# A change to a kernel

A Trainium2 kernel in Tile for eight cores. Each change is traced through the code before it is run; then its result is given, and at the end why.

## The inputs

From the reference program:

~~~python
D_MODEL = 1024
BATCH = 1
SEQ = 128
DEPTH = 1
DEC_BATCH = 1
DEC_SEQ = 512
PAST_LEN = 128
GRID_W = 64
FFT_GROUPS = 4
FFT_GC = 128
FFT_W = FFT_GROUPS * FFT_GC
SGU_GROUPS = 4
SGU_GC = 128
SGU_W = SGU_GROUPS * SGU_GC
SGU_CHUNK = 128
GLA_H = 4
GLA_DK = 128
GLA_DV = 256
GLA_LR = 16
GLA_GATE_NORM = 16.0
GLA_CHUNK = 64
D_FF = 2816
N_BRANCH = 3
N_ADA = 6
LN_EPS = 1e-5
SPLITS = [FFT_W, SGU_W, SGU_W, GLA_H * GLA_DK, GLA_H * GLA_DK, GLA_H * GLA_DV, GLA_H * GLA_DV, 2 * GLA_LR, N_BRANCH * D_MODEL]
D_IN = sum(SPLITS)
kernel_name = "hybrid_fourier_sgu_gla_diffusion_step"
_first_inputs = setup_float32
_narrow_inputs = setup_float32
~~~

The reference program's inputs, by name, type and shape, before any split over the cores:

~~~text
x_prompt: bfloat16 [1, 128, 1024]
x_sample: bfloat16 [1, 512, 1024]
state_gla: bfloat16 [1, 1, 2, 4, 128, 256]
c: bfloat16 [1, 1024]
c_ctx: bfloat16 [1024]
w_in: bfloat16 [1, 1024, 7712]
b_merge: bfloat16 [1, 3, 1024]
w_fft_out: bfloat16 [1, 512, 1024]
sgu_g: bfloat16 [1, 512]
sgu_ws: bfloat16 [1, 4, 128, 128]
sgu_b: bfloat16 [1, 4, 128]
w_sgu_out: bfloat16 [1, 512, 1024]
gla_w2: bfloat16 [1, 2, 16, 512]
gla_b: bfloat16 [1, 2, 512]
gla_norm_g: bfloat16 [1, 256]
w_gla_out: bfloat16 [1, 1024, 1024]
w_o: bfloat16 [1, 1024, 1024]
ln1_g: bfloat16 [1, 1024]
ln1_b: bfloat16 [1, 1024]
w_ada: bfloat16 [1, 1024, 6144]
b_ada: bfloat16 [1, 6144]
w_up: bfloat16 [1, 1024, 5632]
w_dw: bfloat16 [1, 3, 3, 2816]
b_dw: bfloat16 [1, 2816]
w_down: bfloat16 [1, 2816, 1024]
ln2_g: bfloat16 [1, 1024]
ln2_b: bfloat16 [1, 1024]
~~~

## The kernel

This version passes the check below. Parts that the changes do not touch are left out, as marked.

~~~python
import numpy as np
import concourse.bass as bass
from concourse import mybir
ALL = ("core_a", "core_b", "hbm")
PAIR = ("core_a", "core_b")
G8 = [list(range(8))]
BF = mybir.dt.bfloat16
F32 = mybir.dt.float32
A = mybir.AluOpType
ACT = mybir.ActivationFunctionType
EPS = 1e-5
ALPHA = 2.0 ** 0.25
I32 = mybir.dt.int32
def input_shard_spec():
    return {
        "sgu_ws": (None, PAIR, None, None),
        "sgu_b": (None, PAIR, None),
        "sgu_g": (None, ALL),
        "gla_w2": (None, None, None, PAIR),
        "gla_b": (None, None, PAIR),
        "gla_norm_g": (None, "hbm"),
        "state_gla": (None, None, None, PAIR, None, "hbm"),
# ... lines 23 to 66 left out
def kernel(tc, ins, outs):
# ... lines 68 to 70 left out
    class Ordered:
        def __init__(self, eng):
            self.eng = eng
        def __getattr__(self, name):
            f = getattr(self.eng, name)
            def call(*a, **k):
                return tc.keep_in_program_order(f(*a, **k))
            return call
    v_, s_, g_, t_ = [Ordered(e) for e in (nc.vector, nc.scalar, nc.gpsimd, nc.tensor)]
# ... lines 80 to 85 left out
    oh_d = nc.inline_tensor(oh_np.astype(b16), name="c_oh")
    xp = ins["x_prompt"]
    xs = ins["x_sample"]
    w_in = ins["w_in"]
    w_ada = ins["w_ada"]
    with tc.sbuf_pool(name="sb", bufs=1) as sb, tc.psum_pool(name="ps", bufs=1) as ps:
        share = dict(
            xt="R10a", rsv="R10a", xn="R10b", ocr="R10b", yr="R10b", hT="R10c", part="R10c",
            dft="R8a", dg="R8a", afr="R5c", h2r0="R5c", ubr="R5d", h2r1="R5d",
            eP0="E0", gel0="E0", eP1="E1", gel1="E1", eN0="E2", gel2="E2", eN1="E3", act0="E3", qT="E4", act1="E4", kT="E5", act2="E5", sm0="sm0", tr="E8", ors="E8", rc="E9", mT="E9", fT="E6", afs="E6", o2="E7", ubs="E7",
            w_g0="R2h", w_os0="R2h", w_g1="R2i", w_os1="R2i", w_r="R2j", gb10="R2j", w_f="R2k", gb11="R2k",
            ada1="R4a", ap_="R4a",
            W0="R5a", x1="R5a", W1="R5b", tt="R5b",
            w_q="R2a", xn2="R2a", w_k="R2b", yo="R2b", m1="R2c", rg="R2d", m2="R2d",
            sp="R2e", m3="R2e", junk="R2f", xlo="R2f", S0="R2g", xhi="R2g",
        )
        def T(shape, dt, name):
            return sb.tile(shape, dt, name=name, tag=share.get(name, name))
        def big(name):
            return ps.tile([128, 1024], F32, tag="big", bufs=2, name=name)
        def sm(name, dt=F32):
            return ps.tile([128, 512] if dt == F32 else [128, 1024], dt, tag="sm", bufs=4, name=name)
        pid = nc.sync.partition_id()
        pair = pid // 2
        half = pid % 2
        def act(out, in_, func, **k):
            return s_.activation(out, in_, func, **k)
        flight = []
        def nosync(r, prev):
            tc.add_manual_dep(r.ins, prev.ins.name, mybir.DependencyInfo(mybir.DependencyClass.NoSync, mybir.DependencyReason.DATA), reason="order")
            return r
        def ld(dst, src, after=None):
            r = nc.sync.dma_start(out=dst, in_=src)
            n = dst.dtype_size() if hasattr(dst, "dtype_size") else 2
            row = dst.shape[-1] * n
            tot = n
            for e in dst.shape:
                tot *= e
            est = tot / (330.0 if row >= 512 else 180.0) / 1000.0
            dep, ahead = None, 0.0
            for prev, e in reversed(flight):
                if ahead >= 3.6:
                    dep = prev
                    break
                ahead += e
            for d in (dep, after):
                if d is not None:
                    tc.add_manual_dep(
                        r.ins, d.ins.name,
                        mybir.DependencyInfo(mybir.DependencyClass.Sync, mybir.DependencyReason.DATA), reason="load order")
            flight.append((r, est))
            return r
        def wcols(dst, w, col, n, k0=0, k1=8):
            ld(dst, w[0, 128 * k0:128 * k1, bass.ds(col, n)].rearrange("(k p) c -> p k c", p=128))
        crow = T([16, 128], BF, "crow")
        nc.scalar.dma_start(out=crow[0:8, :], in_=ins["c"][0, :].rearrange("(k p) -> k p", p=128))
        nc.scalar.dma_start(out=crow[8:16, :], in_=ins["c_ctx"][:].rearrange("(k p) -> k p", p=128))
        cst = T([128, 8, 128], BF, "cst")
        nc.scalar.dma_start(out=cst[:], in_=cc_d[:, :, :])
        ident = cst[:, 0, :]
        ada1 = T([128, 8, 256], BF, "ada1")
        nc.sync.dma_start(out=ada1[:], in_=w_ada[0, :, bass.ds(pid * 256, 256)].rearrange("(k p) c -> p k c", p=128))
        brow = T([6, 128], BF, "brow")
        xt = T([128, 5, 1024], BF, "xt")
        for i in range(5):
            src = xs[0, 128 * i:128 * i + 128, :] if i < 4 else xp[0, :, :]
            (nc.scalar if i % 2 else nc.sync).dma_start(out=xt[:, i, :], in_=src)
        nc.sync.dma_start(out=brow[0:2, :], in_=ins["b_ada"][0, bass.ds(pid * 256, 256)].rearrange("(q p) -> q p", p=128))
        nc.sync.dma_start(out=brow[2:6, :], in_=ins["b_ada"][0, bass.ds(pid * 512 + 2048, 512)].rearrange("(q p) -> q p", p=128))
        vrow = T([4, 128], BF, "vrow")
        nc.gpsimd.dma_start(out=vrow[0:3, :], in_=ins["b_merge"][0, :, :])
        nc.gpsimd.dma_start(out=vrow[3:4, :], in_=ins["gla_norm_g"][:, :])
        w_ulr = T([128, 8, 96], BF, "w_ulr")
        ld(w_ulr[:, :, 64:96], w_in[0, :, 4608:4640].rearrange("(k p) c -> p k c", p=128))
        wcols(w_ulr[:, :, 0:64], w_in, pid * 64 + 512, 64)
        w2t = T([128, 256], BF, "w2t")
        g_.memset(w2t[64:128, :], 0.0)
        nc.gpsimd.dma_start(out=w2t[64:80, 0:128], in_=ins["gla_w2"][0, 0, :, :])
        nc.gpsimd.dma_start(out=w2t[80:96, 128:256], in_=ins["gla_w2"][0, 1, :, :])
        nc.gpsimd.dma_start(out=w2t[96:97, :], in_=ins["gla_b"][0, :, :].rearrange("(o d) k -> o (d k)", o=1))
        w_k = T([128, 8, 128], BF, "w_k")
        wcols(w_k[:], w_in, pair * 128 + 2048, 128)
        w_vv = T([128, 8, 192], BF, "w_vv")
        wcols(w_vv[:, :, 64:192], w_in, pid * 128 + 2560, 128)
# ... lines 170 to 176 left out
        w_f = T([128, 8, 128], BF, "w_f")
# ... lines 178 to 180 left out
        wsg = T([128, 128], BF, "wsg")
# ... lines 182 to 190 left out
        wdr = T([10, 352], BF, "wdr")
# ... lines 192 to 208 left out
        for nm, t, j in (("w_sgu_out", w_so, 4), ("w_fft_out", w_fo, 4), ("w_gla_out", w_go, 8)):
# ... lines 210 to 215 left out
        CT = (128, 128, 96)
# ... lines 217 to 221 left out
        v_.memset(mhalf[:], -0.5)
        def rsqrt_act(dst, var):
            act(dst, var, ACT.Abs_reciprocal_sqrt, bias=eps_t[0:var.shape[0], :])
        def rsqrt_pool(dst, src, pre=1.0):
            v_.tensor_scalar(dst, src, pre, EPS, A.mult, A.add)
            g_.tensor_tensor(dst, dst, mhalf[:, 0:dst.shape[1]], A.pow)
        def wide(name, use_big=False):
            if use_big:
                return [(big(name), 0, 640)]
            return [(sm(name + "a"), 0, 512), (sm(name + "b"), 512, 640)]
        def part_of(p, a, b):
            for t, c0, c1 in p:
                if c0 <= a and b <= c1:
                    return t[:, a - c0:b - c0]
            raise AssertionError
        def each(p, f):
            for t, c0, c1 in p:
                f(t[:, 0:c1 - c0], slice(c0, c1))
        def send(col, d, s, sem, **kw):
            inc = col.remote_dma_broadcast_einops(d, s, remote_sem=sem, **kw)
            tc.keep_in_program_order(col.last_trigger)
            return inc
        def exchange(pairs, stream=None, **kw):
            with tc.collective(replica_groups=G8, shared_outs=[d for d, _ in pairs], sems=len(pairs), stream=stream) as col:
                for (d, s), sem in zip(pairs, col.sems):
                    inc = send(col, d, s, sem, **kw)
                    col.wait_inc(sem, inc, acquire=[d])
        ce = T([16, 128], F32, "ce")
        act(ce[:], crow[:], ACT.Tanh, scale=0.5)
# ... lines 251 to 262 left out
        def mods_mm(adat, nq, name):
            pm = sm("pm_" + name)
            pmv = pm[:, 0:2 * nq].rearrange("p (q c) -> p q c", c=2)
            for q in range(nq):
                for k in range(8):
                    t_.matmul(pmv[:, q, :], lhsT=adat[:, k, 128 * q:128 * q + 128], rhs=cview[:, k, :], start=(k == 0), stop=(k == 7))
            return pmv
        def mods_add(pmv, nq, boff, name):
            mo = T([128, nq, 2], F32, "mo_" + name)
            v_.tensor_tensor(mo[:], pmv, bT[:, boff:boff + nq].unsqueeze(2).to_broadcast([128, nq, 2]), A.add)
            return mo
# ... lines 274 to 278 left out
        sm0 = T([128, 2], F32, "sm0")
        junk = T([128, 1024], BF, "junk")
        def stat0(i):
            for h in range(2):
                v_.bn_stats(st0[:, i, h, :], xt[:, i, 512 * h:512 * h + 512])
            v_.bn_aggr(mv0[:, i, :], st0[:, i].rearrange("p a b -> p (a b)"))
# ... lines 285 to 287 left out
        vecT = T([128, 4], F32, "vecT")
# ... lines 289 to 297 left out
        def neg(i):
            v_.scalar_tensor_tensor(nb0[:, i:i + 1], mv0[:, i, 0:1], -1.0, rs0[:, i:i + 1], A.mult, A.mult)
        def norm_act(i):
            act(xn[:, i, :], xt[:, i, :], ACT.Identity, scale=rs0[:, i:i + 1], bias=nb0[:, i:i + 1])
        def norm_dve(i):
            v_.tensor_scalar(xn[:, i, :], xt[:, i, :], mv0[:, i, 0:1], rs0[:, i:i + 1], A.subtract, A.mult)
# ... lines 304 to 322 left out
        v_.tensor_scalar_add(sc1[:], rm1[:, 8:16, :], 1.0)
        def pmm(p, w, n, k0, k1):
            for k in range(k0, k1):
                for a, b in ((0, 512), (512, 640)):
                    t_.matmul(part_of(p, a, b)[0:n, :], lhsT=w[:, k, :], rhs=hT[:, k, a:b], start=(k == 0), stop=(k == 7))
        def proj(name, w, n=128, use_big=False):
            p = wide(name, use_big)
            pmm(p, w, n, 0, 8)
            return p
        def busy(n):
            pw_ = sm("pw_")
            for _ in range(n):
                t_.matmul(pw_[:, 0:512], lhsT=ident, rhs=cst[:, 0:4, :].rearrange("p a b -> p (a b)"), start=True, stop=True)
# ... lines 336 to 351 left out
        v_.tensor_copy(ul[0:96, :], p_u[0:96, 0:640])
        kT = T([128, 640], BF, "kT")
        v_.tensor_copy(kT[:], p_k[:, 0:640])
        vvg = T([128, 5, 192], BF, "vvg")
        vv = vvg[:, :, 64:192]
        def vproj(b):
            p_v = sm("p_v%d" % b)
            n = 2 if b < 2 else 1
            for i in range(2 * b, 2 * b + n):
                for k in range(8):
                    t_.matmul(p_v[:, 192 * (i % 2):192 * (i % 2) + 192], lhsT=hT[:, k, 128 * i:128 * i + 128], rhs=w_vv[:, k, :], start=(k == 0), stop=(k == 7))
            v_.tensor_copy(vvg[:, 2 * b:2 * b + n, :], p_v[:, 0:192 * n].rearrange("p (t f) -> p t f", f=192))
        vproj(0)
        sp = T([128, 5, 256], BF, "sp")
        pz = big("pz")
        pz4 = sm("pz4")
        for i in range(5):
            o = pz[:, 256 * i:256 * i + 256] if i < 4 else pz4[:, 0:256]
            t_.matmul(o, lhsT=ul[64:97, 128 * i:128 * i + 128], rhs=w2t[64:97, :], start=True, stop=True)
        act(sp[:, 0:4, :], pz[:].rearrange("p (i f) -> p i f", i=4), ACT.Softplus, scale=-1.0)
        act(sp[:, 4, :], pz4[:, 0:256], ACT.Softplus, scale=-1.0)
        vproj(1)
        pG, eN, eP, dec, kg = [], [], [], [], []
        for d in range(2):
            pG.append(big("pG%d" % d))
            for i in range(5):
                t_.matmul(pG[d][:, 128 * i:128 * i + 128], lhsT=sp[:, i, 128 * d:128 * d + 128], rhs=cst[:, 1 + d, :], start=True, stop=True)
            eN.append(T([128, 640], BF, "eN%d" % d))
            eP.append(T([128, 640], BF, "eP%d" % d))
# ... lines 381 to 400 left out
        qT = T([128, 640], BF, "qT")
        each(p_q, lambda p, sl: act(qT[:, sl], p, ACT.Copy, scale=128.0 ** -0.5))
        S = [T([128, 10, 128], BF, "S%d" % d) for d in range(2)]
        W = [T([128, 10, 128], F32, "W%d" % d) for d in range(2)]
# ... lines 405 to 419 left out
        def state(d, c, pc):
            if d == 0:
                act(S[d][:, c, :], W[d][:, pc, :], ACT.Copy, scale=dec[d][:, pc:pc + 1])
            else:
                g_.tensor_scalar(S[d][:, c, :], W[d][:, pc, :], dec[d][:, pc:pc + 1], 0.0, A.mult, A.add)
        def scan(n):
            for d in range(2):
                c = n if d == 0 else 7 - n
                o = 512 * (c % 2) + 128 * (c // 2)
                u = pU[d][:, o:o + 128]
                if n == 0:
                    v_.tensor_tensor(W[d][:, c, :], u, s0[:, d, :], A.add)
                else:
                    pc = c - 1 if d == 0 else c + 1
                    state(d, c, pc)
                    v_.scalar_tensor_tensor(W[d][:, c, :], W[d][:, pc, :], dec[d][:, pc:pc + 1], u, A.mult, A.add)
        p_r = proj("p_r", w_r)
        for n in range(3):
            scan(n)
        tr = T([128, 640], BF, "tr")
        rc = T([128, 640], BF, "rc")
        rg = T([128, 640], F32, "rg")
        each(p_r, lambda p, sl: act(tr[:, sl], p, ACT.Tanh, scale=0.5))
        each(p_r, lambda p, sl: act(rc[:, sl], p, ACT.Copy))
        p_f = proj("p_f", w_f)
        qg, am = [], []
        for d in range(2):
            qg.append(T([128, 640], BF, "qg%d" % d))
            v_.tensor_mul(qg[d][:], qT[:], eP[d][:])
        def intra(d):
            pA = wide("pA%d" % d)
            for i in range(5):
                sl = slice(128 * i, 128 * i + 128)
                t_.matmul(part_of(pA, 128 * i, 128 * i + 128), lhsT=kg[d][:, sl], rhs=qg[d][:, sl], start=True, stop=True)
            return pA
        def mask(d, pA):
            a_ = T([128, 640], BF, "am%d" % d)
            each(pA, lambda p, sl: v_.tensor_tensor(
                a_[:, sl].rearrange("p (i c) -> p i c", c=128), p.rearrange("p (i c) -> p i c", c=128),
                cst[:, 3 + d, :].unsqueeze(1).to_broadcast([128, (sl.stop - sl.start) // 128, 128]), A.mult))
            am.append(a_)
        pA0 = intra(0)
        for n in range(3, 5):
            scan(n)
        fT = T([128, 640], BF, "fT")
        each(p_f, lambda p, sl: act(fT[:, sl], p, ACT.Copy))
        pA1 = intra(1)
        for n in range(5, 8):
            scan(n)
        mask(0, pA0)
        mask(1, pA1)
        for d in range(2):
            state(d, 9 if d == 0 else 8, 8 if d == 0 else 9)
        v_.scalar_tensor_tensor(rg[:], tr[:], 1.0, rc[:], A.add, A.mult)
        p_o = big("p_o")
        for i in range(5):
            sl = slice(128 * i, 128 * i + 128)
            mm = [(vv[:, i, :], am[0][:, sl], sl), (vv[:, i, :], am[1][:, sl], sl)]
            for c in (2 * i, 2 * i + 1):
                cl = slice(64 * c, 64 * c + 64)
                for d in range(2):
                    first = (c == (0 if d == 0 else 7)) if c < 8 else (c == (8 if d == 0 else 9))
                    if first and c >= 8:
                        continue
                    lt = s0[:, d, :] if first else S[d][:, c, :]
                    mm.append((lt, qg[d][:, cl], cl))
            for n, (lt, rh, osl) in enumerate(mm):
                t_.matmul(p_o[:, osl], lhsT=lt, rhs=rh, start=(n == 0), stop=(n == len(mm) - 1), skip_group_check=True)
        ocs = T([128, 640], BF, "ocs")
        CUT = ((0, 384), (384, 640))
        for c0, c1 in CUT:
            v_.scalar_tensor_tensor(ocs[:, c0:c1], p_o[:, c0:c1], vecT[:, 3:4], rg[:, c0:c1], A.mult, A.mult)
        o2 = T([128, 640], BF, "o2")
        act(o2[:], p_o[:, 0:640], ACT.Square)
        ocr = T([128, 8, 640], BF, "ocr")
        exchange([(ocr[:, :, c0:c1], ocs[:, c0:c1]) for c0, c1 in CUT], "o", repeat="R (p m) f -> S (R p) m f", sizes=dict(m=8))
        vg = T([128, 5, 64], F32, "vg")
        uT = T([64, 640], BF, "uT")
        act(vg[:], vvg[:, :, 0:64], ACT.Gelu_apprx_tanh)
        act(uT[:], ul[0:64, :], ACT.Gelu_apprx_tanh)
        p_p = big("p_p")
        for i in range(5):
            t_.matmul(p_p[:, 128 * i:128 * i + 128], lhsT=fT[:, 128 * i:128 * i + 128], rhs=cst2[:], start=True, stop=True)
        fp = T([128, 5, 128], BF, "fp")
        act(fp[:], p_p[:, 0:640].rearrange("p (i c) -> p i c", i=5), ACT.Copy)
        vst = T([128, 5, 6], F32, "vst")
        for i in range(5):
            v_.bn_stats(vst[:, i, :], vg[:, i, :])
        vsr = T([128, 8, 5, 6], F32, "vsr")
        exchange([(vsr[:], vst[:])], "v", repeat="R p a b -> S p R a b")
        for d in range(2):
            b = 9 if d == 0 else 8
            g_.tensor_scalar(fin[:, d, :], W[d][:, b, :], dec[d][:, b:b + 1], 0.0, A.mult, A.add)
        tg = []
        def gate(n):
            p_g = proj("p_g%d" % n, w_g[n])
            t = T([128, 640], BF, "tg%d" % n)
            each(p_g, lambda p, sl: act(t[:, sl], p, ACT.Tanh, scale=0.5, bias=vecT[:, n:n + 1]))
            tg.append(t)
        gate(0)
        p_s = sm("p_s")
        for i in range(5):
            t_.matmul(p_s[:, i:i + 1], lhsT=o2[:, 128 * i:128 * i + 128], rhs=one_t[:], start=True, stop=True)
        sss = T([128, 5], F32, "sss")
        v_.tensor_copy(sss[:], p_s[:, 0:5])
        ssr = T([128, 8, 5], F32, "ssr")
        exchange([(ssr[:], sss[:])], "s", repeat="R p f -> S p R f")
        wsT = T([128, 128], BF, "wsT")
        pw = sm("pw", BF)
        t_.transpose(pw[:, 0:128], wsg[:], ident)
        v_.tensor_copy(wsT[:], pw[:, 0:128])
        wdT = T([128, 3, 10], F32, "wdT")
        pwd = sm("pwd", BF)
        for ct in range(3):
            t_.transpose(pwd[0:CT[ct], 16 * ct:16 * ct + 10], wdr[:, 128 * ct:128 * ct + CT[ct]], ident[0:10, 0:10])
        for ct in range(3):
            v_.tensor_copy(wdT[0:CT[ct], ct, :], pwd[0:CT[ct], 16 * ct:16 * ct + 10])
        p_a = big("p_a")
        for i in range(4):
            for e in range(2):
                t_.matmul(p_a[0:64, 0:512], lhsT=fp[:, i, 64 * e:64 * e + 64], rhs=dft[:, e, i, :], start=(i == 0 and e == 0), stop=(i == 3 and e == 1))
        for e in range(2):
            t_.matmul(p_a[0:64, 512:640], lhsT=fp[:, 4, 64 * e:64 * e + 64], rhs=dfp[:, e, :], start=(e == 0), stop=(e == 1))
        afs = T([64, 640], BF, "afs")
        act(afs[:], p_a[0:64, 0:640], ACT.Copy)
        afr = T([128, 4, 640], BF, "afr")
        exchange([(afr[:], afs[:])], "a", repeat="R (p m) f -> S (R p) m f", sizes=dict(m=4))
        vmv = T([128, 5, 2], F32, "vmv")
        vs2 = T([128, 5, 8, 6], F32, "vs2")
# ... lines 549 to 568 left out
        ubs = T([64, 640], BF, "ubs")
# ... lines 570 to 572 left out
        fir = T([128, 2, 8, 128], BF, "fir")
# ... lines 574 to 578 left out
        act(rst[:].rearrange("p h i -> p (h i)"), s4[:].rearrange("p h i -> p (h i)"), ACT.Abs_reciprocal_sqrt, scale=1.0 / 256, bias=eps_t[:])
        def rowgate_t(n, off, mul):
            gc = T([128, 2, 8], BF, "gc%d" % n)
            v_.tensor_copy(gc[:], rm2[:, off:off + 8, :].rearrange("p k c -> p c k"))
            pg = sm("pgT", BF)
            t_.transpose(pg[0:16, 0:128], gc[:].rearrange("p c k -> p (c k)"), ident)
            gr = T([16, 128], BF, "gr%d" % n)
            v_.tensor_scalar_mul(gr[:], pg[0:16, 0:128], mul)
            return gr
        def rowgate(n, c, gr):
            pb = big("pb%d%d" % (n, c))
            for k in range(8):
                t_.matmul(pb[:, 128 * k:128 * k + 128], lhsT=oh[:, 8 * c + k, :], rhs=gr[:], start=True, stop=True)
            gbt = T([128, 1024], BF, "gb%d%d" % (n, c))
            act(gbt[:], pb[:, :], ACT.Copy)
            return gbt
        def yout(name, w, src, nk, cuts, use_big=False):
            p = wide(name, use_big)
            for a, b in cuts:
                for j in range(nk):
                    t_.matmul(part_of(p, a, b), lhsT=w[:, j, :], rhs=src[:, j, a:b], start=(j == 0), stop=(j == nk - 1))
            return p
        gr1 = rowgate_t(0, 0, 0.5)
        m1 = T([128, 640], F32, "m1")
        m2 = T([128, 640], F32, "m2")
        m3 = T([128, 640], F32, "m3")
        mT = T([128, 640], BF, "mT")
        ya = yout("ya", w_fo, afr, 4, ((0, 512), (512, 640)))
        each(ya, lambda p, sl: v_.scalar_tensor_tensor(m1[:, sl], tg[0][:, sl], 1.0, p, A.add, A.mult))
        gb1 = [rowgate(0, c, gr1) for c in range(2)]
        rsb = T([128, 5, 128], BF, "rsb")
        v_.tensor_copy(
            rsb[:].rearrange("p i (h q) -> p h i q", h=4),
            rst[:].unsqueeze(3).to_broadcast([128, 4, 5, 32]))
        p_b = big("p_b")
        for i in range(5):
            t_.matmul(p_b[:, 128 * i:128 * i + 128], lhsT=rsb[:, i, :], rhs=ident, start=True, stop=True)
        ors = T([128, 640], BF, "ors")
        act(ors[:], p_b[:, 0:640], ACT.Copy)
        yb = yout("yb", w_so, ubr, 4, ((0, 512), (512, 640)))
        c0, c1 = CUT[0]
        mul0 = v_.tensor_tensor(ocr[:, :, c0:c1], ocr[:, :, c0:c1], ors[:, c0:c1].unsqueeze(1).to_broadcast([128, 8, c1 - c0]), A.mult)
        each(yb, lambda p, sl: v_.scalar_tensor_tensor(m2[:, sl], tg[1][:, sl], 1.0, p, A.add, A.mult))
        g_.tensor_tensor(m1[:], m1[:], m2[:], A.add)
        c0, c1 = CUT[1]
        v_.tensor_tensor(ocr[:, :, c0:c1], ocr[:, :, c0:c1], ors[:, c0:c1].unsqueeze(1).to_broadcast([128, 8, c1 - c0]), A.mult)
        yc = wide("yc", True)[0][0]
        for a, b in ((0, 384), (384, 512), (512, 640)):
            for j in range(8):
                t_.matmul(yc[:, a:b], lhsT=w_go[:, j, :], rhs=ocr[:, j, a:b], start=(j == 0), stop=(j == 7))
        w_os = [T([128, 1024], BF, "w_os%d" % c) for c in range(2)]
        for c in range(2):
            v_.tensor_mul(w_os[c][:], w_o[:], gb1[c][:])
        for n, (c0, c1) in enumerate(CUT):
            v_.scalar_tensor_tensor(m3[:, c0:c1], tg[2][:, c0:c1], 1.0, yc[:, c0:c1], A.add, A.mult)
            v_.tensor_tensor(mT[:, c0:c1], m3[:, c0:c1], m1[:, c0:c1], A.add)
        lnv = {}
        for nm in ("ln1_g", "ln1_b", "ln2_g", "ln2_b"):
            lnv[nm] = T([80, 1024], BF, nm)
            ld(lnv[nm][:], ins[nm][0:1, :].to_broadcast([80, 1024]), after=mul0)
        w_ua = T([128, 8, 352], BF, "w_ua")
        w_ug = T([128, 8, 352], BF, "w_ug")
        for w, off in ((w_ua, 0), (w_ug, 2816)):
            for h in range(2):
                wcols(w[:, 4 * h:4 * h + 4, :], ins["w_up"], pid * 352 + off, 352, 4 * h, 4 * h + 4)
        w_dn = T([128, 3, 1024], BF, "w_dn")
        for ct in range(3):
            ld(w_dn[0:CT[ct], ct, :], ins["w_down"][0, 128 * ct:128 * ct + CT[ct], :])
        for d in range(2):
            nc.sync.dma_start(
                out=outs[2][0, 0, d, :, :, :].rearrange("h k v -> k h v"),
                in_=fir[:, d, :, :].rearrange("p (h s) v -> p h (s v)", s=2))
        def rscatter(nm, stream, p, partial, middle):
            part = T([128, 5, 1024], BF, "part")
            rsv = T([128, 5, 1024], BF, "rsv")
            with tc.collective(replica_groups=G8, shared_outs=[rsv[:]], sems=5, stream=stream) as col:
                for i in range(5):
                    if i % 3 < 2 or nm == "p_y":
                        pd = big("pd_%s%d" % (nm, i))
                        pd = [pd[:, 0:512], pd[:, 512:1024]]
                    else:
                        pd = [sm("pd_%s%d%d" % (nm, i, h))[:] for h in range(2)]
                    partial(pd, i)
                    v_.tensor_copy(part[:, i, 0:512], pd[0])
                    act(part[:, i, 512:1024], pd[1], ACT.Copy)
                    inc = send(col, rsv[:, i, :], part[:, i, :], col.sems[i], rearrange="R (S j) n -> S (R j) n", sizes=dict(j=16))
                    col.wait_inc(col.sems[i], inc, acquire=[rsv[:, i, :]])
            middle()
            for i in range(5):
                for h in range(2):
                    t_.matmul(p[h][0:80, :], lhsT=rsel[:, i, :], rhs=rsv[:, i, 512 * h:512 * h + 512], start=False, stop=(i == 4))
            return [t[0:80, :] for t in p]
        def base1(p):
            for h in range(2):
                sl = slice(512 * h, 512 * h + 512)
                t_.matmul(p[h][0:80, :], lhsT=cst[0:80, 6, 0:80], rhs=xo[:, sl], start=True, stop=False)
                t_.matmul(p[h][0:80, :], lhsT=cst[0:80, 7, 0:80], rhs=xo[:, sl], start=False, stop=False)
        def partial1(p, i):
            for h in range(2):
                t_.matmul(p[h], lhsT=mT[:, 128 * i:128 * i + 128], rhs=w_os[i // 4][:, 512 * h:512 * h + 512], start=True, stop=True)
        p_x = [sm("p_x0"), sm("p_x1")]
        base1(p_x)
        gb2 = []
        sc2 = T([128, 8, 2], F32, "sc2")
        def middle1():
            v_.tensor_scalar_add(sc2[:], rm2[:, 16:24, :], 1.0)
            gr2 = rowgate_t(1, 24, 1.0)
            gb2.extend(rowgate(1, c, gr2) for c in range(2))
        p_x = rscatter("p_x", "r", p_x, partial1, middle1)
        dg = T([128, 27, 128], BF, "dg")
        for ct in range(3):
            n = CT[ct]
            for tp in range(9):
                g_.tensor_scalar(dg[0:n, 9 * ct + tp, 0:n], ident[0:n, 0:n], wdT[0:n, ct, tp:tp + 1], 0.0, A.mult, A.add)
        def lnorm(t, name):
            st = T([80, 2, 6], F32, "st_" + name)
            mv = T([80, 2], F32, "mv_" + name)
            rs = T([80, 1], F32, "rs_" + name)
            for h in range(2):
                v_.bn_stats(st[:, h, :], t[h])
            v_.bn_aggr(mv[:], st[:].rearrange("p a b -> p (a b)"))
            rsqrt_act(rs[:], mv[:, 1:2])
            return mv, rs
        def affine(p, gname, bname, name, out):
            mv, rs = lnorm(p, name)
            tt = T([80, 1024], F32, "tt")
            for h in range(2):
                sl = slice(512 * h, 512 * h + 512)
                v_.scalar_tensor_tensor(tt[:, sl], p[h], mv[:, 0:1], lnv[gname][:, sl], A.subtract, A.mult)
                v_.scalar_tensor_tensor(out[:, sl], tt[:, sl], rs[:], lnv[bname][:, sl], A.mult, A.add)
# ... lines 709 to 718 left out
        with tc.collective(replica_groups=G8, shared_outs=[h2r[0][:], h2r[1][:]], sems=2) as col:
            for h in range(2):
# ... lines 721 to 724 left out
                for c, sl in ((0, slice(0, 64)), (1, slice(64, 80))):
# ... lines 726 to 731 left out
                    v_.tensor_tensor(th[:], pv[:, :, sl], sc2[:, 4 * h:4 * h + 4, c].unsqueeze(2).to_broadcast([128, 4, n]), A.mult)
                    v_.tensor_tensor(h2[h][:, :, sl], th[:], rm2[:, 8 + 4 * h:12 + 4 * h, c].unsqueeze(2).to_broadcast([128, 4, n]), A.add)
                inc = send(col, h2r[h][:], h2[h][:], col.sems[h], repeat="R p k f -> S p R k f")
                col.wait_inc(col.sems[h], inc, acquire=[h2r[h][:]])
        def up(name, w, ct):
            p = big(name)
            n = CT[ct]
            for k in range(8):
                lt = w[:, k, 128 * ct:128 * ct + n]
                r = h2r[k // 4][:, :, k % 4, :].rearrange("p r (i j) -> p i r j", i=5)
                t_.matmul(p[0:n, 0:512], lhsT=lt, rhs=r[:, 0:4], start=(k == 0), stop=(k == 7))
                t_.matmul(p[0:n, 512:640], lhsT=lt, rhs=r[:, 4], start=(k == 0), stop=(k == 7))
            return p
        ap_ = T([128, 3, 10, 66], BF, "ap_")
        pp_ = T([128, 3, 130], BF, "pp_")
        g_.memset(ap_[:], 0.0)
        g_.memset(pp_[:], 0.0)
        xhi = T([80, 1024], BF, "xhi")
        xlo = T([80, 1024], BF, "xlo")
        act(xhi[:], x1[:], ACT.Copy, scale=ALPHA)
        v_.scalar_tensor_tensor(xlo[:], x1[:], ALPHA, xhi[:], A.mult, A.subtract)
        busy(8)
        def base2(p):
            for h in range(2):
                sl = slice(512 * h, 512 * h + 512)
                t_.matmul(p[h][0:80, :], lhsT=ident[0:80, 0:80], rhs=xhi[:, sl], start=True, stop=False)
                t_.matmul(p[h][0:80, :], lhsT=ident[0:80, 0:80], rhs=xlo[:, sl], start=False, stop=False)
        p_y = [sm("p_y0"), sm("p_y1")]
        base2(p_y)
        w_ds = [w_dn, T([128, 3, 1024], BF, "w_ds1")]
        actv = []
        for ct in range(3):
            n = CT[ct]
            p_a2 = up("p_ua%d" % ct, w_ua, ct)
            v_.tensor_copy(ap_[0:n, ct, 1:9, 1:65], p_a2[0:n, 0:512].rearrange("p (r c) -> p r c", r=8))
            act(pp_[0:n, ct, 1:129], p_a2[0:n, 512:640], ACT.Copy)
            p_g2 = up("p_ug%d" % ct, w_ug, ct)
            p_c = wide("p_c%d" % ct)
            for tp in range(9):
                dy, dx = tp // 3, tp % 3
                t_.matmul(part_of(p_c, 0, 512)[0:n, :], lhsT=dg[0:n, 9 * ct + tp, 0:n], rhs=ap_[0:n, ct, dy:dy + 8, dx:dx + 64], start=(tp == 0), stop=(tp == 8))
            for dx in range(3):
                t_.matmul(part_of(p_c, 512, 640)[0:n, :], lhsT=dg[0:n, 9 * ct + 3 + dx, 0:n], rhs=pp_[0:n, ct, dx:dx + 128], start=(dx == 0), stop=(dx == 2))
            if ct < 2:
                c = 1 - ct
                for q in range(3):
                    v_.tensor_mul(w_ds[c][0:CT[q], q, :], w_dn[0:CT[q], q, :], gb2[c][0:CT[q], :])
            gel = T([128, 640], BF, "gel%d" % ct)
            actv.append(T([128, 640], BF, "act%d" % ct))
            each(p_c, lambda p, sl: act(gel[0:n, sl], p[0:n, :], ACT.Gelu_apprx_tanh, bias=wdT[0:n, ct, 9:10]))
            v_.tensor_tensor(actv[ct][0:n, :], gel[0:n, :], p_g2[0:n, 0:640], A.mult)
        def partial2(p, i):
            for ct in range(3):
                n = CT[ct]
                for h in range(2):
                    sl = slice(512 * h, 512 * h + 512)
                    t_.matmul(p[h], lhsT=actv[ct][0:n, 128 * i:128 * i + 128], rhs=w_ds[i // 4][0:n, ct, sl], start=(ct == 0), stop=(ct == 2))
        act(warm[:], eps_t[:], ACT.Abs_reciprocal_sqrt)
        p_y = rscatter("p_y", "r", p_y, partial2, lambda: None)
        yo = T([80, 1024], BF, "yo")
        affine(p_y, "ln2_g", "ln2_b", "c", yo)
        yr = T([128, 5, 1024], BF, "yr")
        with tc.collective(replica_groups=G8, shared_outs=[yr[:]], sems=5) as col:
            for i in range(5):
                inc = send(col, yr[:, i, :], yo[16 * i:16 * i + 16, :], col.sems[i], repeat="R p f -> S (R p) f")
                col.wait_inc(col.sems[i], inc, acquire=[yr[:, i, :]])
        for i in range(5):
            dst = outs[1][0, 128 * i:128 * i + 128, :] if i < 4 else outs[0][0, :, :]
            (nc.scalar if i % 2 else nc.sync).dma_start(out=dst, in_=yr[:, i, :])
~~~

## The check

Each version is built for the chip and then run in the instruction-level simulator with its race detector on. The run must end, and the outputs must be finite and agree with the reference within bounds. A version can fail by a data race, a semaphore race, a deadlock, NaN or inf, wrong values, a read of memory that it has not written, or a refusal by the build. The simulator fills memory that was never written with NaN and refuses most reads of bytes that still belong to an earlier tile. Tile gives a tile its slot at its first write; tiles of one tag take their slots in the order in which the code first writes them, while other ready work may be reordered; a deadlock over slots is found when the kernel is built.

## Change 1, to the kernel above

~~~diff
--- before.py
+++ after.py
@@ -1,6 +1,7 @@
 import numpy as np
 import concourse.bass as bass
 from concourse import mybir
+from concourse.libnrt import PhysicalAddress, get_dma_mask_from_physical, logical_to_physical_core_id
 ALL = ("core_a", "core_b", "hbm")
 PAIR = ("core_a", "core_b")
 G8 = [list(range(8))]
@@ -92,7 +93,7 @@
         share = dict(
             xt="R10a", rsv="R10a", xn="R10b", ocr="R10b", yr="R10b", hT="R10c", part="R10c",
             dft="R8a", dg="R8a", afr="R5c", h2r0="R5c", ubr="R5d", h2r1="R5d",
-            eP0="E0", gel0="E0", eP1="E1", gel1="E1", eN0="E2", gel2="E2", eN1="E3", act0="E3", qT="E4", act1="E4", kT="E5", act2="E5", sm0="sm0", tr="E8", ors="E8", rc="E9", mT="E9", fT="E6", afs="E6", o2="E7", ubs="E7",
+            eP0="E0", gel0="E0", eP1="E1", gel1="E1", eN0="E2", gel2="E2", eN1="E3", act0="E3", qT="E4", act1="E4", kT="E5", act2="E5", sm0="sm0", tr="E8", nrm="nrm", ors="E8", rc="E9", mT="E9", fT="E6", afs="E6", o2="E7", ubs="E7",
             w_g0="R2h", w_os0="R2h", w_g1="R2i", w_os1="R2i", w_r="R2j", gb10="R2j", w_f="R2k", gb11="R2k",
             ada1="R4a", ap_="R4a",
             W0="R5a", x1="R5a", W1="R5b", tt="R5b",
@@ -106,6 +107,7 @@
         def sm(name, dt=F32):
             return ps.tile([128, 512] if dt == F32 else [128, 1024], dt, tag="sm", bufs=4, name=name)
         pid = nc.sync.partition_id()
+        pid_a = nc.scalar.partition_id()
         pair = pid // 2
         half = pid % 2
         def act(out, in_, func, **k):
@@ -114,7 +116,7 @@
         def nosync(r, prev):
             tc.add_manual_dep(r.ins, prev.ins.name, mybir.DependencyInfo(mybir.DependencyClass.NoSync, mybir.DependencyReason.DATA), reason="order")
             return r
-        def ld(dst, src, after=None):
+        def ld(dst, src, after=None, limit=3.0):
             r = nc.sync.dma_start(out=dst, in_=src)
             n = dst.dtype_size() if hasattr(dst, "dtype_size") else 2
             row = dst.shape[-1] * n
@@ -124,7 +126,7 @@
             est = tot / (330.0 if row >= 512 else 180.0) / 1000.0
             dep, ahead = None, 0.0
             for prev, e in reversed(flight):
-                if ahead >= 3.6:
+                if ahead >= limit:
                     dep = prev
                     break
                 ahead += e
@@ -135,23 +137,27 @@
                         mybir.DependencyInfo(mybir.DependencyClass.Sync, mybir.DependencyReason.DATA), reason="load order")
             flight.append((r, est))
             return r
-        def wcols(dst, w, col, n, k0=0, k1=8):
-            ld(dst, w[0, 128 * k0:128 * k1, bass.ds(col, n)].rearrange("(k p) c -> p k c", p=128))
+        def wcols(dst, w, col, n, k0=0, k1=8, **k):
+            ld(dst, w[0, 128 * k0:128 * k1, bass.ds(col, n)].rearrange("(k p) c -> p k c", p=128), **k)
         crow = T([16, 128], BF, "crow")
+        brow = T([6, 128], BF, "brow")
+        xt = T([128, 5, 1024], BF, "xt")
+        cst = T([128, 8, 128], BF, "cst")
+        ident = cst[:, 0, :]
+        ada1 = T([128, 8, 256], BF, "ada1")
+        def xload(eng, i):
+            eng.dma_start(out=xt[:, i, :], in_=xs[0, 128 * i:128 * i + 128, :] if i < 4 else xp[0, :, :])
         nc.scalar.dma_start(out=crow[0:8, :], in_=ins["c"][0, :].rearrange("(k p) -> k p", p=128))
         nc.scalar.dma_start(out=crow[8:16, :], in_=ins["c_ctx"][:].rearrange("(k p) -> k p", p=128))
-        cst = T([128, 8, 128], BF, "cst")
         nc.scalar.dma_start(out=cst[:], in_=cc_d[:, :, :])
-        ident = cst[:, 0, :]
-        ada1 = T([128, 8, 256], BF, "ada1")
+        xload(nc.sync, 0)
         nc.sync.dma_start(out=ada1[:], in_=w_ada[0, :, bass.ds(pid * 256, 256)].rearrange("(k p) c -> p k c", p=128))
-        brow = T([6, 128], BF, "brow")
-        xt = T([128, 5, 1024], BF, "xt")
-        for i in range(5):
-            src = xs[0, 128 * i:128 * i + 128, :] if i < 4 else xp[0, :, :]
-            (nc.scalar if i % 2 else nc.sync).dma_start(out=xt[:, i, :], in_=src)
-        nc.sync.dma_start(out=brow[0:2, :], in_=ins["b_ada"][0, bass.ds(pid * 256, 256)].rearrange("(q p) -> q p", p=128))
-        nc.sync.dma_start(out=brow[2:6, :], in_=ins["b_ada"][0, bass.ds(pid * 512 + 2048, 512)].rearrange("(q p) -> q p", p=128))
+        nc.scalar.dma_start(out=brow[0:2, :], in_=ins["b_ada"][0, bass.ds(pid_a * 256, 256)].rearrange("(q p) -> q p", p=128))
+        nc.scalar.dma_start(out=brow[2:6, :], in_=ins["b_ada"][0, bass.ds(pid_a * 512 + 2048, 512)].rearrange("(q p) -> q p", p=128))
+        xload(nc.scalar, 1)
+        xload(nc.sync, 2)
+        xload(nc.scalar, 3)
+        xload(nc.sync, 4)
         vrow = T([4, 128], BF, "vrow")
         nc.gpsimd.dma_start(out=vrow[0:3, :], in_=ins["b_merge"][0, :, :])
         nc.gpsimd.dma_start(out=vrow[3:4, :], in_=ins["gla_norm_g"][:, :])
@@ -362,6 +368,15 @@
                     t_.matmul(p_v[:, 192 * (i % 2):192 * (i % 2) + 192], lhsT=hT[:, k, 128 * i:128 * i + 128], rhs=w_vv[:, k, :], start=(k == 0), stop=(k == 7))
             v_.tensor_copy(vvg[:, 2 * b:2 * b + n, :], p_v[:, 0:192 * n].rearrange("p (t f) -> p t f", f=192))
         vproj(0)
+        wsT = T([128, 128], BF, "wsT")
+        wdT = T([128, 3, 10], F32, "wdT")
+        pw = sm("pw", BF)
+        t_.transpose(pw[:, 0:128], wsg[:], ident)
+        for ct in range(3):
+            t_.transpose(pw[0:CT[ct], 128 + 16 * ct:128 + 16 * ct + 10], wdr[:, 128 * ct:128 * ct + CT[ct]], ident[0:10, 0:10])
+        act(wsT[:], pw[:, 0:128], ACT.Copy)
+        for ct in range(3):
+            act(wdT[0:CT[ct], ct, :], pw[0:CT[ct], 128 + 16 * ct:128 + 16 * ct + 10], ACT.Copy)
         sp = T([128, 5, 256], BF, "sp")
         pz = big("pz")
         pz4 = sm("pz4")
@@ -441,7 +456,6 @@
         rg = T([128, 640], F32, "rg")
         each(p_r, lambda p, sl: act(tr[:, sl], p, ACT.Tanh, scale=0.5))
         each(p_r, lambda p, sl: act(rc[:, sl], p, ACT.Copy))
-        p_f = proj("p_f", w_f)
         qg, am = [], []
         for d in range(2):
             qg.append(T([128, 640], BF, "qg%d" % d))
@@ -461,13 +475,14 @@
         pA0 = intra(0)
         for n in range(3, 5):
             scan(n)
+        mask(0, pA0)
+        pA1 = intra(1)
+        p_f = proj("p_f", w_f)
+        for n in range(5, 8):
+            scan(n)
+        mask(1, pA1)
         fT = T([128, 640], BF, "fT")
         each(p_f, lambda p, sl: act(fT[:, sl], p, ACT.Copy))
-        pA1 = intra(1)
-        for n in range(5, 8):
-            scan(n)
-        mask(0, pA0)
-        mask(1, pA1)
         for d in range(2):
             state(d, 9 if d == 0 else 8, 8 if d == 0 else 9)
         v_.scalar_tensor_tensor(rg[:], tr[:], 1.0, rc[:], A.add, A.mult)
@@ -488,11 +503,23 @@
         ocs = T([128, 640], BF, "ocs")
         CUT = ((0, 384), (384, 640))
         for c0, c1 in CUT:
-            v_.scalar_tensor_tensor(ocs[:, c0:c1], p_o[:, c0:c1], vecT[:, 3:4], rg[:, c0:c1], A.mult, A.mult)
+            o_sent = v_.scalar_tensor_tensor(ocs[:, c0:c1], p_o[:, c0:c1], vecT[:, 3:4], rg[:, c0:c1], A.mult, A.mult)
         o2 = T([128, 640], BF, "o2")
         act(o2[:], p_o[:, 0:640], ACT.Square)
         ocr = T([128, 8, 640], BF, "ocr")
         exchange([(ocr[:, :, c0:c1], ocs[:, c0:c1]) for c0, c1 in CUT], "o", repeat="R (p m) f -> S (R p) m f", sizes=dict(m=8))
+        lnv = {}
+        for nm in ("ln1_g", "ln1_b", "ln2_g", "ln2_b"):
+            lnv[nm] = T([80, 1024], BF, nm)
+            ld(lnv[nm][:], ins[nm][0:1, :].to_broadcast([80, 1024]), after=o_sent, limit=1.5)
+        w_ua = T([128, 8, 352], BF, "w_ua")
+        w_ug = T([128, 8, 352], BF, "w_ug")
+        for w, off in ((w_ua, 0), (w_ug, 2816)):
+            for h in range(2):
+                wcols(w[:, 4 * h:4 * h + 4, :], ins["w_up"], pid * 352 + off, 352, 4 * h, 4 * h + 4, limit=1.5)
+        w_dn = T([128, 3, 1024], BF, "w_dn")
+        for ct in range(3):
+            ld(w_dn[0:CT[ct], ct, :], ins["w_down"][0, 128 * ct:128 * ct + CT[ct], :], limit=1.5)
         vg = T([128, 5, 64], F32, "vg")
         uT = T([64, 640], BF, "uT")
         act(vg[:], vvg[:, :, 0:64], ACT.Gelu_apprx_tanh)
@@ -524,16 +551,6 @@
         v_.tensor_copy(sss[:], p_s[:, 0:5])
         ssr = T([128, 8, 5], F32, "ssr")
         exchange([(ssr[:], sss[:])], "s", repeat="R p f -> S p R f")
-        wsT = T([128, 128], BF, "wsT")
-        pw = sm("pw", BF)
-        t_.transpose(pw[:, 0:128], wsg[:], ident)
-        v_.tensor_copy(wsT[:], pw[:, 0:128])
-        wdT = T([128, 3, 10], F32, "wdT")
-        pwd = sm("pwd", BF)
-        for ct in range(3):
-            t_.transpose(pwd[0:CT[ct], 16 * ct:16 * ct + 10], wdr[:, 128 * ct:128 * ct + CT[ct]], ident[0:10, 0:10])
-        for ct in range(3):
-            v_.tensor_copy(wdT[0:CT[ct], ct, :], pwd[0:CT[ct], 16 * ct:16 * ct + 10])
         p_a = big("p_a")
         for i in range(4):
             for e in range(2):
@@ -598,13 +615,14 @@
                 for j in range(nk):
                     t_.matmul(part_of(p, a, b), lhsT=w[:, j, :], rhs=src[:, j, a:b], start=(j == 0), stop=(j == nk - 1))
             return p
-        gr1 = rowgate_t(0, 0, 0.5)
         m1 = T([128, 640], F32, "m1")
         m2 = T([128, 640], F32, "m2")
         m3 = T([128, 640], F32, "m3")
         mT = T([128, 640], BF, "mT")
         ya = yout("ya", w_fo, afr, 4, ((0, 512), (512, 640)))
         each(ya, lambda p, sl: v_.scalar_tensor_tensor(m1[:, sl], tg[0][:, sl], 1.0, p, A.add, A.mult))
+        gr1 = rowgate_t(0, 0, 0.5)
+        gr2 = rowgate_t(1, 24, 1.0)
         gb1 = [rowgate(0, c, gr1) for c in range(2)]
         rsb = T([128, 5, 128], BF, "rsb")
         v_.tensor_copy(
@@ -616,12 +634,15 @@
         ors = T([128, 640], BF, "ors")
         act(ors[:], p_b[:, 0:640], ACT.Copy)
         yb = yout("yb", w_so, ubr, 4, ((0, 512), (512, 640)))
-        c0, c1 = CUT[0]
-        mul0 = v_.tensor_tensor(ocr[:, :, c0:c1], ocr[:, :, c0:c1], ors[:, c0:c1].unsqueeze(1).to_broadcast([128, 8, c1 - c0]), A.mult)
+        def rescale(n):
+            c0, c1 = CUT[n]
+            for eng, m0, m1_ in ((g_, 6, 8), (v_, 0, 6)):
+                o = ocr[:, m0:m1_, c0:c1]
+                eng.tensor_tensor(o, o, ors[:, c0:c1].unsqueeze(1).to_broadcast([128, m1_ - m0, c1 - c0]), A.mult)
+        rescale(0)
         each(yb, lambda p, sl: v_.scalar_tensor_tensor(m2[:, sl], tg[1][:, sl], 1.0, p, A.add, A.mult))
-        g_.tensor_tensor(m1[:], m1[:], m2[:], A.add)
-        c0, c1 = CUT[1]
-        v_.tensor_tensor(ocr[:, :, c0:c1], ocr[:, :, c0:c1], ors[:, c0:c1].unsqueeze(1).to_broadcast([128, 8, c1 - c0]), A.mult)
+        rescale(1)
+        v_.tensor_tensor(m1[:], m1[:], m2[:], A.add)
         yc = wide("yc", True)[0][0]
         for a, b in ((0, 384), (384, 512), (512, 640)):
             for j in range(8):
@@ -632,22 +653,6 @@
         for n, (c0, c1) in enumerate(CUT):
             v_.scalar_tensor_tensor(m3[:, c0:c1], tg[2][:, c0:c1], 1.0, yc[:, c0:c1], A.add, A.mult)
             v_.tensor_tensor(mT[:, c0:c1], m3[:, c0:c1], m1[:, c0:c1], A.add)
-        lnv = {}
-        for nm in ("ln1_g", "ln1_b", "ln2_g", "ln2_b"):
-            lnv[nm] = T([80, 1024], BF, nm)
-            ld(lnv[nm][:], ins[nm][0:1, :].to_broadcast([80, 1024]), after=mul0)
-        w_ua = T([128, 8, 352], BF, "w_ua")
-        w_ug = T([128, 8, 352], BF, "w_ug")
-        for w, off in ((w_ua, 0), (w_ug, 2816)):
-            for h in range(2):
-                wcols(w[:, 4 * h:4 * h + 4, :], ins["w_up"], pid * 352 + off, 352, 4 * h, 4 * h + 4)
-        w_dn = T([128, 3, 1024], BF, "w_dn")
-        for ct in range(3):
-            ld(w_dn[0:CT[ct], ct, :], ins["w_down"][0, 128 * ct:128 * ct + CT[ct], :])
-        for d in range(2):
-            nc.sync.dma_start(
-                out=outs[2][0, 0, d, :, :, :].rearrange("h k v -> k h v"),
-                in_=fir[:, d, :, :].rearrange("p (h s) v -> p h (s v)", s=2))
         def rscatter(nm, stream, p, partial, middle):
             part = T([128, 5, 1024], BF, "part")
             rsv = T([128, 5, 1024], BF, "rsv")
@@ -678,12 +683,10 @@
                 t_.matmul(p[h], lhsT=mT[:, 128 * i:128 * i + 128], rhs=w_os[i // 4][:, 512 * h:512 * h + 512], start=True, stop=True)
         p_x = [sm("p_x0"), sm("p_x1")]
         base1(p_x)
-        gb2 = []
         sc2 = T([128, 8, 2], F32, "sc2")
         def middle1():
             v_.tensor_scalar_add(sc2[:], rm2[:, 16:24, :], 1.0)
-            gr2 = rowgate_t(1, 24, 1.0)
-            gb2.extend(rowgate(1, c, gr2) for c in range(2))
+            busy(6)
         p_x = rscatter("p_x", "r", p_x, partial1, middle1)
         dg = T([128, 27, 128], BF, "dg")
         for ct in range(3):
@@ -742,6 +745,10 @@
                 t_.matmul(p[0:n, 0:512], lhsT=lt, rhs=r[:, 0:4], start=(k == 0), stop=(k == 7))
                 t_.matmul(p[0:n, 512:640], lhsT=lt, rhs=r[:, 4], start=(k == 0), stop=(k == 7))
             return p
+        for d in range(2):
+            nc.sync.dma_start(
+                out=outs[2][0, 0, d, :, :, :].rearrange("h k v -> k h v"),
+                in_=fir[:, d, :, :].rearrange("p (h s) v -> p h (s v)", s=2))
         ap_ = T([128, 3, 10, 66], BF, "ap_")
         pp_ = T([128, 3, 130], BF, "pp_")
         g_.memset(ap_[:], 0.0)
@@ -750,7 +757,8 @@
         xlo = T([80, 1024], BF, "xlo")
         act(xhi[:], x1[:], ACT.Copy, scale=ALPHA)
         v_.scalar_tensor_tensor(xlo[:], x1[:], ALPHA, xhi[:], A.mult, A.subtract)
-        busy(8)
+        gb2 = [rowgate(1, c, gr2) for c in range(2)]
+        busy(4)
         def base2(p):
             for h in range(2):
                 sl = slice(512 * h, 512 * h + 512)
@@ -760,6 +768,9 @@
         base2(p_y)
         w_ds = [w_dn, T([128, 3, 1024], BF, "w_ds1")]
         actv = []
+        yr = T([128, 5, 1024], BF, "yr")
+        for i in range(5):
+            g_.memset(yr[:, i, :], 0.0)
         for ct in range(3):
             n = CT[ct]
             p_a2 = up("p_ua%d" % ct, w_ua, ct)
@@ -789,12 +800,31 @@
         act(warm[:], eps_t[:], ACT.Abs_reciprocal_sqrt)
         p_y = rscatter("p_y", "r", p_y, partial2, lambda: None)
         yo = T([80, 1024], BF, "yo")
-        affine(p_y, "ln2_g", "ln2_b", "c", yo)
-        yr = T([128, 5, 1024], BF, "yr")
+        mv, rs = lnorm(p_y, "c")
+        nb = T([80, 1], F32, "nb_c")
+        nrm = T([80, 512], BF, "nrm")
+        tt = T([80, 1024], F32, "tt")
+        v_.scalar_tensor_tensor(tt[:, 0:512], p_y[0], mv[:, 0:1], lnv["ln2_g"][:, 0:512], A.subtract, A.mult)
+        v_.scalar_tensor_tensor(nb[:], mv[:, 0:1], -1.0, rs[:], A.mult, A.mult)
+        act(nrm[:], p_y[1], ACT.Identity, scale=rs[:], bias=nb[:])
+        v_.scalar_tensor_tensor(yo[:, 0:512], tt[:, 0:512], rs[:], lnv["ln2_b"][:, 0:512], A.mult, A.add)
+        for eng, c0, c1 in ((g_, 384, 512), (v_, 0, 384)):
+            eng.tensor_tensor(nrm[:, c0:c1], nrm[:, c0:c1], lnv["ln2_g"][:, 512 + c0:512 + c1], A.mult)
+            eng.tensor_tensor(yo[:, 512 + c0:512 + c1], nrm[:, c0:c1], lnv["ln2_b"][:, 512 + c0:512 + c1], A.add)
         with tc.collective(replica_groups=G8, shared_outs=[yr[:]], sems=5) as col:
-            for i in range(5):
-                inc = send(col, yr[:, i, :], yo[16 * i:16 * i + 16, :], col.sems[i], repeat="R p f -> S (R p) f")
-                col.wait_inc(col.sems[i], inc, acquire=[yr[:, i, :]])
+            for arm in tc.SwitchCoreId([mybir.EngineType.Pool], n=128):
+                r = arm.logical % 8
+                first = logical_to_physical_core_id(arm.logical - r, arm.node_id_4)
+                pa = PhysicalAddress.from_phys(first, node_id=arm.node_id_4)
+                mask_of = [
+                    get_dma_mask_from_physical(logical_to_physical_core_id(arm.logical - r + q, arm.node_id_4), first) for q in range(8)]
+                for i in range(5):
+                    col.remote_dma(
+                        yr[16 * r:16 * r + 16, i, :], yo[16 * i:16 * i + 16, :], remote_sem=col.sems[i],
+                        pid=pa.pnc, routing_id=pa.rid, dma_engine_mask=mask_of[r])
+                if r == 0:
+                    for i in range(5):
+                        col.wait_inc(col.sems[i], sum(bin(m).count("1") for m in mask_of), acquire=[yr[:, i, :]])
         for i in range(5):
             dst = outs[1][0, 128 * i:128 * i + 128, :] if i < 4 else outs[0][0, :, :]
             (nc.scalar if i % 2 else nc.sync).dma_start(out=dst, in_=yr[:, i, :])
~~~

### Trace

1. Hunks in order.
   - New import of three physical-core helpers.
   - New tag `nrm`, and `pid_a` on the scalar queue.
   - `ld` takes `limit`, default 3.0 (was a fixed 3.6); `wcols` forwards keywords.
   - Start-up loads reordered; both `brow` loads move to the scalar queue.
   - `wsT`/`wdT` are built after `vproj(0)` in one `sm` tile, `pw`.
   - `p_f`, `mask(0)`, `mask(1)` and `fT` are reordered.
   - `o_sent` is kept; the `lnv`, `w_ua`, `w_ug`, `w_dn` loads move after exchange "o".
   - `gr1` moves after `ya`, and `gr2` joins it.
   - The rescale of `ocr` is split between Pool (m 6:8) and Vector (m 0:6); the `m1+m2` add moves to Vector.
   - `middle1` loses `gr2`/`gb2` and gains `busy(6)`; `gb2` is built after `xlo`; `busy(8)` becomes `busy(4)`.
   - The `outs[2]` stores move later.
   - `yr` is zeroed by Pool before the `ct` loop.
   - The last `affine` is written out with `nrm` and `nb`.
   - The last broadcast becomes per-core `remote_dma` inside `tc.SwitchCoreId`.

2. Start-up. `brow`, `xt`, `cst`, `ada1` are declared earlier, but a slot is taken at first write. Every `xt[:, i, :]`, i = 0..4, is still loaded once: 0, 2, 4 on sync and 1, 3 on scalar. `brow` rows 0:2 and 2:6 use `pid_a * 256` and `pid_a * 512 + 2048`, the old offsets in a register of the issuing engine. Nothing is lost.

3. Load throttling. Can `after=o_sent` form a cycle on the sync queue? `o_sent` is the second trip of the `CUT` loop, a Vector op needing `p_o`, `vecT` and `rg`. Those depend on loads printed earlier in the code (`w_r`, `w_k`, `w_vv`, `w2t` and others). The moved loads follow them, and each `dep` names an earlier entry of `flight`. The edges point backwards only. The moved tiles have no entry in `share`, so each holds its own tag and displaces nobody.

4. `pw`. `sm("pw", BF)` is 1024 x 2 = 2048 bytes, one bank. Transposes write columns 0:128, then 128:138, 144:154, 160:170. Starts are even and the count 10 is even, so every two-byte pair fills an aligned word, which is the condition the Trainium skill gives for a transpose landing where addressed. The skill also says such a transpose clears bits but not data and never accumulates, so the four can share the bank. The ScalarE copies read bf16 PSUM, which is legal, on rows 0:128, 0:128, 0:96, exactly those written. Writes of `wsg` and `wdr` are left out, but both tiles are created before this point. `wdT` is later read at `[0:n, ct, ...]` with the same n. Closed.

5. `sm` slots around the scan, four of them. The old order was p_r(2), p_f(2), pA0(2), pA1(2); the new one is p_r, pA0, pA1, p_f. pA1 needs p_r freed by the `tr` and `rc` activations, which precede it on ScalarE. p_f needs pA0 freed by `mask(0)`, now on Vector right after `scan(4)`. `scan(3)` and `scan(4)` need `pU` and `state`, none of which needs p_f or pA1. `scan(5..7)` follow and need only `pU`. Then `mask(1)` frees pA1, `fT` frees p_f, and `gate(0)` takes the next pair. No wait points forward. `am` is appended in order 0, 1, as `am[0]`, `am[1]` expect.

6. `w_f` shares R2k with `gb11`, and `w_r` shares R2j with `gb10`. Their last readers, `p_f` and `p_r`, precede the first writes of `gb10`/`gb11`, now after `xlo`. `fT` and `afs` share E6: `fT` is read by `p_p`, before `afs`. Order holds.

7. `gr1`, `gr2`. After `ya` (two `sm`), the two `pgT` tiles take the other two; `yb` takes the pair freed by the `m1` ops, which come earlier on Vector. `gc0`/`gc1` and `gr0`/`gr1` are separate tags. `rm2[:, 24:32, :]` comes from the same tile whose 0:8 is read beside it; its writer is left out. Later `p_x` holds two `sm`, the pd pair at i = 2 the other two, and `busy(6)` follows their evacuation. `gb2` uses two `big` tiles, each freed by a ScalarE copy before `up(0)` needs it. Python name `gr2` is bound before use.

8. Rescale. Pool touches m 6:8 and Vector m 0:6 of the same columns, disjoint bytes, SBUF only, so Pool is legal. `yc` reads j 0..7, and Tile's tracked dependencies cover both writers. `m1+m2` on Vector comes after both `m2` parts and before `m3`/`mT`.

9. `yr`, R10b after `xn` and `ocr`. Its first write is now the Pool memset. `ocr`'s last reader is `yc`, far earlier, so the slot is free. Do those memsets hold Pool in a cycle? The h2 collective and `dg` precede them in Pool order; nothing later feeds `yc`. No.

10. Last norm. `nrm[:] = rs*p_y[1] - mean*rs` in [80,512], then times `ln2_g[512:]` plus `ln2_b[512:]`: the same affine as before. Cuts 0:384 and 384:512 cover 512. `yo[:, 0:512]` comes from `tt`. ScalarE reads `p_y[1]` after the `bn_stats` that feed `rs`, while Vector reads `p_y[0]`, another bank. `nrm` adds 1 KiB per partition; the total cannot be formed from the printed lines.

11. Last collective. With r = logical % 8, `first` is the physical core of rank 0, and `pa` names it as destination. Trip r = 0 sends `yo[16i:16i+16]` to `yr[0:16, i, :]` of rank 0; r = 3 to `yr[48:64, i, :]`; r = 7 to `yr[112:128, i, :]`. Row order matches the old `S (R p) f`. Rank 0 waits for the sum of the popcounts of all eight masks per semaphore, and each sender passes `mask_of[r]`, so the sum names every sender once. This is a gather to rank 0, no longer a broadcast.

12. What of ranks 1..7? They run no wait, and the final stores `in_=yr[:, i, :]` read the Pool zeros. The bytes are written, so no NaN and no unwritten read. Their `outs[0]` and `outs[1]` are zeros. Whether the comparison takes these outputs from rank 0 or from every core is not in the printed lines. The explicit zeroing exists only so that those stores read finite bytes, which fits a comparison on rank 0.

13. Is rank 0's memset ordered before remote writes land? `shared_outs=[yr[:]]` declares `yr` at the opening, in the form every earlier exchange uses, where remote writes also land in reused slots. Whether raw `remote_dma` takes the same ready signals is builder behaviour not printed. Independently, every sender's `yo` needs `rsv` data that rank 0 sends in the p_y collective, and rank 0's Pool issues those sends after its memsets in Pool order. Issue order is not completion.

14. Weighing. No slot cycle, illegal operand or lost write was found. The riskiest new access is the remote write into rank 0's `yr`, closed by `col.wait_inc(col.sems[i], sum(bin(m).count("1") for m in mask_of), acquire=[yr[:, i, :]])`. Zeros on ranks 1..7 would be wrong values if all cores were compared. The likelier forecast is a pass, with that doubt open.

Verdict before the run: it passes the check (chance of passing: 60 in 100).

### Result

The version passed the check.

## Why change 1 passed

A near version read memory that it had not written, or went out of bounds:

~~~text
concourse.bass_interp.WorkerFailure: Worker process crashed during simulation: 2 (exit code 1), 3 (exit code 1), 4 (exit code 1), 5 (exit code 1), 6 (exit code 1), 7 (exit code 1), 8 (exit code 1)
Worker 2 raised RuntimeError: Attempt to read data for sbuf tensor yr_1490 (id: 178) accessed memory that's potentially conflicting with
- ocr_691 (line 104, id: 90)
(The other workers' errors are in this exception's `raised`, and on stderr.)
~~~

From that version to this one:

~~~diff
--- before.py
+++ after.py
@@ -769,4 +769,7 @@
         w_ds = [w_dn, T([128, 3, 1024], BF, "w_ds1")]
         actv = []
+        yr = T([128, 5, 1024], BF, "yr")
+        for i in range(5):
+            g_.memset(yr[:, i, :], 0.0)
         for ct in range(3):
             n = CT[ct]
@@ -809,5 +812,4 @@
             eng.tensor_tensor(nrm[:, c0:c1], nrm[:, c0:c1], lnv["ln2_g"][:, 512 + c0:512 + c1], A.mult)
             eng.tensor_tensor(yo[:, 512 + c0:512 + c1], nrm[:, c0:c1], lnv["ln2_b"][:, 512 + c0:512 + c1], A.add)
-        yr = T([128, 5, 1024], BF, "yr")
         with tc.collective(replica_groups=G8, shared_outs=[yr[:]], sems=5) as col:
             for arm in tc.SwitchCoreId([mybir.EngineType.Pool], n=128):
~~~

The place that could most easily break is `yr` on the seven cores that receive nothing. Every core runs the final stores, `in_=yr[:, i, :]`, but the last `remote_dma` targets only the core named by `first`, and only the arm with `r == 0` announces a gain and acquires `yr`. `wait_inc` itself executes nothing; on the other cores no remote write fills the tile.

`yr` shares tag R10b with `xn` and `ocr`, so without a local write those stores read bytes last owned by `ocr`. The near version's message says this of worker 2, the only worker whose error is printed: workers 2 to 8 crashed, and worker 2 read `yr_1490` where the memory was "potentially conflicting with" `ocr_691`. Worker 1 is not in the crash list, consistent with the one receiving core.

The line that prevents it is `g_.memset(yr[:, i, :], 0.0)`, run for i = 0..4, which covers all five slices on every core and makes `yr` the owner of the slot. The deciding rule, that the simulator refuses most reads of bytes that still belong to an earlier tile, these stores' among them, comes from the check and the message. On the receiving core the announced count, the sum of the eight masks' bits, holds its stores until the data has landed. That zeros on seven cores are accepted is shown by the pass, not by a printed line.

On a chip. No chip run of this version is shown, and a pass in the simulator leaves that open.

The trace in hindsight. The forecast was right. Step 12 decided it: the other cores "read the Pool zeros", so nothing unwritten is read.

Step 12's "They run no wait" is true in that the other arms call no `wait_inc`; in rank 0's arm `wait_inc` only declares: step 11's "Rank 0 waits" is true of the stores that read `yr`, through `acquire=`. Those stores come after the join, so on the other cores too they wait for the largest announced count, which the join pads up there without any data arriving.

False: step 12's "The explicit zeroing exists only so that those stores read finite bytes". The near version failed not on NaN but on `yr` bytes still belonging to `ocr`; the memset also takes over the slot.

The result settles step 12's doubt about which cores are compared, and, for the simulator, step 13's about the memset against remote writes. Two details are also false, without changing the forecast: step 3 lists `w_r` among the printed loads, but its load is left out; and step 5 says `scan(5..7)` "need only `pU`", but each also calls `state` and reads `W` and `dec`. Steps 4 and 7 rested partly on left-out writers, step 13 on builder behaviour.

To carry over. When a broadcast becomes a gather to one core but all cores still run the code that reads the destination, check that each non-receiving core writes that tile locally first, especially where its tag was held by an earlier tile.
